# A change to a kernel

A Trainium2 kernel in Tile. Each change is traced through the code before it is run; then its result is given, and at the end why.

## The inputs

From the reference program:

~~~python
D_MODEL = 1024
BATCH = 1
SEQ = 256
DEPTH = 1
MEM_LEN = 256
DA_HEADS = 8
DA_DK = D_MODEL // (2 * DA_HEADS)
DA_DV = 2 * DA_DK
Q_BLOCK = 128
RET_HEADS = 4
RET_DV = D_MODEL // RET_HEADS
RET_DK = RET_DV // 2
RET_CHUNK = 128
MEM_HEADS = 4
MEM_DH = D_MODEL // MEM_HEADS
N_BRANCH = 3
BRANCH_W = D_MODEL
N_GROUPS = 4
EXPERTS_PER_GROUP = 4
N_EXPERTS = N_GROUPS * EXPERTS_PER_GROUP
EXPERT_TOPK = 2
D_FF_EXPERT = D_MODEL // 2
DEEPNORM_ALPHA = (2.0 * DEPTH) ** 0.25
DEEPNORM_BETA = (8.0 * DEPTH) ** -0.25
EPS = 1e-5
SPLIT_SIZES = (DA_HEADS * 2 * DA_DK, DA_HEADS * 2 * DA_DK, DA_HEADS * DA_DV,
               RET_HEADS * RET_DK, RET_HEADS * RET_DK, RET_HEADS * RET_DV, RET_HEADS * RET_DV,
               MEM_HEADS * MEM_DH, N_BRANCH * D_MODEL)
SPLIT_POINTS = tuple(int(v) for v in np.cumsum(SPLIT_SIZES)[:-1])
IN_WIDTH = int(sum(SPLIT_SIZES))
VALUE_SLOTS = (2, 5)
kernel_name = 'hybrid_diffattn_retention_memxattn_hmoe_deepnorm'
~~~

The reference program's inputs, by name, type and shape:

~~~text
x: float32 [1, 256, 1024]
mem: float32 [1, 256, 1024]
w_in: float32 [1, 1024, 10240]
b_gate: float32 [1, 3072]
w_mem_kv: float32 [1, 1024, 2048]
da_lambda: float32 [1, 4, 64]
da_norm_g: float32 [1, 128]
ret_gn_g: float32 [1, 1024]
ret_gn_b: float32 [1, 1024]
w_branch: float32 [1, 3, 1024, 1024]
w_o: float32 [1, 1024, 1024]
ln1_g: float32 [1, 1024]
ln1_b: float32 [1, 1024]
w_rg: float32 [1, 1024, 4]
b_rg: float32 [1, 4]
w_re: float32 [1, 1024, 16]
b_re: float32 [1, 16]
w1: float32 [1, 16, 1024, 512]
w3: float32 [1, 16, 1024, 512]
w2: float32 [1, 16, 512, 1024]
ln2_g: float32 [1, 1024]
ln2_b: float32 [1, 1024]
~~~

## The kernel

This version passes the check below. Parts that the changes do not touch are left out, as marked.

~~~python
import math
from contextlib import ExitStack
import concourse.bass as bass
import concourse.tile as tile
from concourse import mybir
from concourse._compat import with_exitstack
from concourse.masks import make_identity
F32 = mybir.dt.float32
F32R = mybir.dt.float32r
BF16 = mybir.dt.bfloat16
I32 = mybir.dt.int32
AF = mybir.ActivationFunctionType
OP = mybir.AluOpType
AX = mybir.AxisListType
PSUM = bass.MemoryType.PSUM
T, D = 256, 1024
KC = D // 128
NT = T // 128
ALPHA = 2.0 ** 0.25
EPS = 1e-5
LAM0 = 0.2
DA_H, RET_H, MEM_H = 8, 4, 4
NE = 16
FF = 512
SLOTS = 64
BIG = 1e30
RAW_BUFS = 8
HL_BUFS = 4
MEM_AT = (0, 1, 1, 2, 3, 5, 6, 7)
DA_AT = (0, 1, 2, 3, 5, 6, 7, 8, 10)
RET_AT = (0, 1, 2, 4)
AHEAD = (6,) * 16
SEL = 8
RW = (3, 4, 5)
G0 = (0, 1, 2, 3, 4, 5, 6, 7)
LO = 1
POOL = (0, 1, 4, 6)
GATHER = (10, 13, 17, 21, 25, 28, 32, 34)
BACK = (37, 40, 45, 50)
BACK0 = (48, 50, 52, 56)
TURN = 2
TURN1 = 4
PROD1 = 5
PROD = 3
SCAT = 3
ROWS = (4, 4, 19, 22)
SPREAD = (6, 9, 18, 21)
FINE = 16
HOT = (0, 10)
WARM = (8, 8, 28)
FALLBACK = True
class Weights:
    def __init__(self, nc, pools, halves, plain=(), pieces={}):
        self.nc = nc
        self.raw_p, self.hl_p, self.region = pools
# ... lines 56 to 60 left out
        self.raw, self.hl, self.where = {}, {}, {}
# ... lines 62 to 67 left out
    def load(self, where=None, parts=1):
        if self.loaded == len(self.halves) or (where is not None and where not in self.lent):
            return
        i = self.loaded
        parts = self.pieces.get(i, parts)
        if where is None:
            t = self.raw_p.tile([128, 4, 512], F32, name="raw")
        else:
            t = self.region(where, [128, 4, 512], name="lraw")
        for v, src in self.halves[i]:
            d = v(t)
            n = src.shape[1]
            s = max(1, n // parts)
            for k in range(0, n, s):
                self.nc.sync.dma_start(d[:, k:k + s], src[:, k:k + s])
        self.raw[i], self.where[i] = t, where
        self.loaded += 1
    def lend(self, where):
        self.lent.add(where)
        self.load(where)
    def take_back(self, where):
        self.lent.discard(where)
    def free(self, i):
        del self.raw[i]
        self.load(self.where[i])
    def view(self, j):
        return self.raw[j // 2][:, 2 * (j % 2):2 * (j % 2) + 2, :]
    def copy(self, limit):
        while self.copied < min(self.n, self.done + self.reach) and len(self.hl) < limit and self.copied // 2 in self.raw:
            j = self.copied
            self.copied += 1
            if j // 2 in self.plain:
                continue
            hi = self.hl_p.tile([128, 2, 512], F32R, name="hi")
            lo = self.hl_p.tile([128, 2, 512], F32R, name="lo")
            self.nc.scalar.copy(hi, self.view(j))
            self.hl[j] = (hi, lo)
    def rest(self, count):
        while self.ready < self.copied and count > 0:
            j = self.ready
            self.ready += 1
            if j // 2 in self.plain:
                continue
            count -= 1
            hi, lo = self.hl[j]
            eng = self.nc.gpsimd if j in self.pool else self.nc.vector
            eng.tensor_sub(lo, self.view(j), hi)
            if j % 2 == 1:
                self.free(j // 2)
    def fill(self, limit):
        self.rest(self.n)
        while True:
            c = self.copied
            self.copy(min(limit, len(self.hl) + 1))
            self.rest(self.n)
            if self.copied == c:
                return
    def parts(self, j):
        return (self.view(j),) if j // 2 in self.plain else self.hl[j]
    def used(self, j):
        self.done = j + 1
        if j // 2 in self.plain:
            if j % 2 == 1:
                self.free(j // 2)
        else:
            del self.hl[j]
def half_views(w):
    v = w.rearrange("(k p) n -> p k n", p=128)
    n = v.shape[1]
    return [[(lambda t: t, v[:, i:i + 4, :])] for i in range(0, n, 4)]
def down_halves(w2):
    v = w2.rearrange("(k p) n -> p k n", p=128)
    return [[(lambda t: t.rearrange("p (k m) n -> p k (m n)", m=2), v[:, i:i + 2, :])] for i in range(0, 4, 2)]
@with_exitstack
def tile_block(
# ... lines 143 to 151 left out
    w_branch: bass.AP,
    w_o: bass.AP,
    ln: bass.AP,
    w_r: bass.AP,
    b_r: bass.AP,
    w1: bass.AP,
    w3: bass.AP,
    w2: bass.AP,
    out: bass.AP,
):
    nc = tc.nc
    ctx.enter_context(tc.manual_schedule())
    consts = ctx.enter_context(tc.tile_pool(name="consts", bufs=1))
    reg = ctx.enter_context(tc.tile_pool(name="reg", bufs=1))
    raw_p = ctx.enter_context(tc.tile_pool(name="rawp", bufs=RAW_BUFS))
    hl_p = ctx.enter_context(tc.tile_pool(name="hlp", bufs=HL_BUFS))
    work = ctx.enter_context(tc.tile_pool(name="work", bufs=2))
    tags = {"mp": ("wA", 2), "row1": ("wA", 2), "row3": ("wB", 2), "sig": ("wB", 2), "mpT": ("wB", 2), "daT": ("wC", 2),
            "dao": ("wC", 2), "daa": ("wD", 2)}
    def temp(shape, name, dt=F32):
        tag, bufs = tags[name]
        return work.tile(shape, dt, name=name, tag=tag, bufs=bufs)
    small = ctx.enter_context(tc.tile_pool(name="small", bufs=2))
    psum = ctx.enter_context(tc.tile_pool(name="psum", bufs=4, space=PSUM))
    def region(i, shape, dt=F32, name="r"):
        return reg.tile(shape, dt, name=f"{name}_{i}", tag=f"R{i}")
    def bank(tag, shape, bufs=4):
        t = psum.tile([128, 512], F32, name=tag, tag=tag, bufs=bufs)
        if shape is None:
            return t
        a, b = shape
        return t.rearrange("p (a b) -> p a b", a=a)
# ... lines 184 to 187 left out
    def block(w, c0):
        return half_views(w[:, c0:c0 + 512])
    def add(kind, g, src, c0):
        names.append((kind, g))
        halves.extend(block(src, c0))
# ... lines 193 to 226 left out
    W = Weights(nc, (raw_p, hl_p, region), halves, plain, {len(halves) - i: 2 for i in range(1, FINE)})
    cols_t = consts.tile([128, 24 + 8 + 8 + 1 + 16], F32, name="cols_t")
    mraw = raw_p.tile([128, KC, T], F32, name="raw")
# ... lines 230 to 235 left out
    xraw = raw_p.tile([128, KC, T], F32, name="raw")
# ... lines 237 to 241 left out
    nc.scalar.dma_start(lam_t, bass.AP(tensor=da_lambda.tensor, offset=da_lambda.offset, ap=[[0, 128], [1, 256]]))
    def split_to(hi, lo, src, step):
        n = src.shape[1]
        for k in range(0, n, step):
            nc.scalar.copy(hi[:, k:k + step], src[:, k:k + step])
            nc.vector.tensor_sub(lo[:, k:k + step], src[:, k:k + step], hi[:, k:k + step])
    junk = consts.tile([128, 128], F32, name="junk")
# ... lines 249 to 265 left out
    ident = consts.tile([128, 128], F32, name="ident")
    make_identity(nc, ident)
    dist = reg.tile([128, 384], F32, name="dist", tag="dist")
# ... lines 269 to 276 left out
    decay = reg.tile([128, RET_H, 256], F32, name="decay", tag="sel")
    for h in range(RET_H):
        nc.scalar.activation(decay[:, h, :], rel, AF.Exp, scale=math.log(1.0 - 2.0 ** (-5.0 - h)))
    before = consts.tile([128, 128], BF16, name="before")
# ... lines 281 to 283 left out
    ones = consts.tile([128, 128], BF16, name="ones")
    nc.gpsimd.memset(ones, 1.0)
    lower = consts.tile([128, 4, 4], F32, name="lower")
# ... lines 287 to 289 left out
    mhalf = consts.tile([128, 2], F32, name="mhalf")
    nc.gpsimd.memset(mhalf, -0.5)
    slot1 = consts.tile([128, SLOTS], F32, name="slot1")
    nc.gpsimd.iota(slot1, pattern=[[1, SLOTS]], base=1, channel_multiplier=0, allow_small_or_imprecise_dtypes=True)
    lprod = temp([128, 2, 64], "daT")
    nc.vector.tensor_mul(lprod, lam_t[:, 0:4:2, :], lam_t[:, 1:4:2, :])
    lsum = small.tile([128, 2], F32, name="lsum", bufs=1)
    nc.vector.reduce_sum(lsum, lprod, axis=AX.X)
    lexp = small.tile([128, 2], F32, name="lexp", bufs=1)
    nc.scalar.activation(lexp, lsum, AF.Exp)
    neglam = consts.tile([128, 1], F32, name="neglam")
    nc.vector.tensor_sub(neglam, lexp[:, 1:2], lexp[:, 0:1])
    nc.vector.tensor_scalar(neglam, neglam, -LAM0, None, op0=OP.add)
    mm = {}
    def stationary(j, first, hi, lo, ah, al, k0):
        if first:
            mm[j // 4] = [bank("mm", (2, 256)) for _ in range(2)]
        for kk in range(2):
            k = k0 + kk
            for c in range(4):
                p = mm[j // 4][c // 2][:, c % 2, :]
                cs = slice(c * 128, c * 128 + 128)
                for i, (w, a) in enumerate(((hi, ah), (hi, al), (lo, ah))):
                    nc.tensor.matmul(p, w[:, kk, cs], a[:, k, :], start=(k == 0 and i == 0 and c % 2 == 0),
                                     stop=(k == KC - 1 and i == 2), skip_group_check=True)
    def moving(j, first, hi, lo, ah, al, k0):
        if first:
            mm[j // 4] = [bank("mm", None) for _ in range(2)]
        for kk in range(2):
            k = k0 + kk
            for t in range(NT):
                p = mm[j // 4][t]
                ts = slice(t * 128, t * 128 + 128)
                for i, (w, a) in enumerate(((hi, ah), (lo, ah), (hi, al))):
                    nc.tensor.matmul(p, a[:, k, ts], w[:, kk, :], start=(k == 0 and i == 0),
                                     stop=(k == KC - 1 and i == 2))
    R = {}
    R["mk"] = region(4, [128, KC, T], name="mk")
    R["mq"] = region(6, [128, KC, T], name="mq")
    R["mv"] = region(5, [128, NT, D], name="mv")
    def copy_out(dst, src, scale, eng):
        if eng == 0:
            nc.scalar.activation(dst, src, AF.Copy, scale=scale)
        elif scale == 1.0:
            nc.vector.tensor_copy(dst, src)
        else:
            nc.vector.tensor_scalar(dst, src, scale, None, op0=OP.mult)
    def evac_T(key, g, banks, scale):
        for i, p in enumerate(banks):
            c = 4 * g + 2 * i
            copy_out(R[key][:, c:c + 2, :], p, scale, i)
    def evac_rows(key, g, banks):
        for t, p in enumerate(banks):
            copy_out(R[key][:, t, 512 * g:512 * g + 512], p, 1.0, t)
# ... lines 344 to 352 left out
        elif kind in ("mv", "dv", "rv"):
# ... lines 354 to 383 left out
    def at(slot, f, *a):
        side.setdefault(slot, []).append((f, a))
    def rsqrt_eps(dst, src, scale=1.0):
        nc.vector.tensor_scalar(dst, src, scale, EPS, op0=OP.mult, op1=OP.add)
        nc.gpsimd.tensor_tensor(dst, dst, mhalf[:, 0:dst.shape[1]], op=OP.pow)
    M = {}
    def mem_scores(h, t):
        if t == 0:
            M[h, "s"] = bank("sd", (2, 256))
        for i in range(2):
            nc.tensor.matmul(M[h, "s"][:, t, :], R["mq"][:, 2 * h + i, t * 128:t * 128 + 128],
                             R["mk"][:, 2 * h + i, :], start=(i == 0), stop=(i == 1))
    def mem_max(h):
        s = M[h, "s"]
        st = M[h, "st"] = small.tile([128, 4, 2], F32, name="mst")
        nc.vector.reduce_max(st[:, 0, :], s, axis=AX.X)
        nc.vector.tensor_scalar(st[:, 1, :], st[:, 0, :], -1.0, None, op0=OP.mult)
    def mem_exp(h):
        s, st = M.pop((h, "s")), M[h, "st"]
        p = M[h, "p"] = temp([128, 2, 256], "mp")
        for t in range(NT):
            nc.scalar.activation(p[:, t, :], s[:, t, :], AF.Exp, bias=st[:, 1, t:t + 1], accum_out=st[:, 2, t:t + 1])
    def mem_norm(h):
        p, st = M[h, "p"], M.pop((h, "st"))
        nc.vector.reciprocal(st[:, 3, :], st[:, 2, :])
        for t in range(NT):
            nc.vector.tensor_scalar(p[:, t, :], p[:, t, :], st[:, 3, t:t + 1], None, op0=OP.mult)
    def mem_transpose(h):
        p = M.pop((h, "p"))
        b = bank("sd", (2, 256))
        for m in range(2):
            for t in range(NT):
                nc.tensor.transpose(b[:, m, t * 128:t * 128 + 128], p[:, t, m * 128:m * 128 + 128], ident)
        pT = temp([128, 2, 256], "mpT")
        nc.scalar.copy(pT, b)
        M[h, "pT"] = pT
    def mem_av(h, e):
        if e == 0:
            M[h, "y"] = bank("sd", (2, 256))
        for m in range(2):
            c = 256 * h + 128 * e
            nc.tensor.matmul(M[h, "y"][:, e, :], R["mv"][:, m, c:c + 128], M[h, "pT"][:, m, :],
                             start=(m == 0), stop=(m == 1))
        if e == 1:
            y = M.pop((h, "y"))
            if h == 0:
                R["ym"] = region(7, [128, KC, T], name="ym")
            nc.vector.tensor_copy(R["ym"][:, 2 * h:2 * h + 2, :], y)
    A = {}
# ... lines 433 to 447 left out
    def da_max(h):
        z = A[h, "z"]
        st = A[h, "st"] = small.tile([128, 4, 4], F32, name="dst")
        nc.vector.reduce_max(st[:, 0, 0:2], z[:, :, 0:256], axis=AX.X)
        nc.vector.reduce_max(st[:, 0, 2:4], z[:, :, 256:384], axis=AX.X)
        nc.vector.tensor_scalar(st[:, 1, :], st[:, 0, :], -1.0, None, op0=OP.mult)
    def da_exp(h):
        z, st = A[h, "z"], A[h, "st"]
        for i in range(4):
            ks = slice(0, 256) if i < 2 else slice(256, 384)
            nc.scalar.activation(z[:, i % 2, ks], z[:, i % 2, ks], AF.Exp, bias=st[:, 1, i:i + 1],
                                 accum_out=st[:, 2, i:i + 1])
    def da_combine(h):
        z, st = A.pop((h, "z")), A.pop((h, "st"))
        nc.vector.reciprocal(st[:, 3, :], st[:, 2, :])
        nc.vector.tensor_scalar(st[:, 0, 0:4:2], st[:, 3, 1:4:2], neglam, None, op0=OP.mult)
        a = temp([128, 384], "daa")
        for t, ks in ((0, slice(0, 256)), (1, slice(256, 384))):
            nc.vector.tensor_scalar(a[:, ks], z[:, 1, ks], st[:, 0, 2 * t:2 * t + 1], None, op0=OP.mult)
            nc.vector.scalar_tensor_tensor(a[:, ks], z[:, 0, ks], st[:, 3, 2 * t:2 * t + 1], a[:, ks],
                                           op0=OP.mult, op1=OP.add)
        A[h, "a"] = a
    def da_transpose(h):
        a = A.pop((h, "a"))
        b = bank("sd", None)
        for i in range(3):
            nc.tensor.transpose(b[:, i * 128:i * 128 + 128], a[:, i * 128:i * 128 + 128], ident)
        aT = temp([128, 384], "daT")
        nc.scalar.copy(aT, b[:, 0:384])
        A[h, "aT"] = aT
    def da_av(h):
        aT = A.pop((h, "aT"))
        vs = slice(128 * h, 128 * h + 128)
        b = bank("sd", None)
        nc.tensor.matmul(b[:, 0:128], aT[:, 256:384], R["dv"][:, 0, vs], start=True, stop=True)
        for m in range(2):
            nc.tensor.matmul(b[:, 128:256], aT[:, 128 * m:128 * m + 128], R["dv"][:, m, vs], start=(m == 0),
                             stop=(m == 1))
        st = small.tile([128, 2], F32, name="dss")
        for t in range(NT):
            nc.scalar.activation(junk, b[:, 128 * t:128 * t + 128], AF.Square, accum_out=st[:, t:t + 1])
        A[h, "av"], A[h, "ss"] = b, st
    def da_rms(h):
        rs = A[h, "rs"] = small.tile([128, 2], F32, name="drs")
        rsqrt_eps(rs, A.pop((h, "ss")), 1.0 / 128)
    def da_scale(h):
        b, rs = A.pop((h, "av")), A.pop((h, "rs"))
        o = A[h, "o"] = temp([128, 2, 128], "dao")
        for t in range(NT):
            nc.vector.tensor_scalar(o[:, t, :], b[:, 128 * t:128 * t + 128], rs[:, t:t + 1], None, op0=OP.mult)
    def da_out(h):
        o = A.pop((h, "o"))
        b = bank("sd", None)
        for t in range(NT):
            nc.tensor.transpose(b[:, 128 * t:128 * t + 128], o[:, t, :], ident)
        if h == 0:
            R["yd"] = region(6, [128, KC, T], name="yd")
        nc.vector.tensor_scalar(R["yd"][:, h, :], b[:, 0:256], cols_t[:, 40:41], 1.0 - LAM0, op0=OP.mult, op1=OP.mult)
    G = {}
    def ret_scores(h):
        b = bank("sd", None)
        nc.tensor.matmul(b[:, 0:256], R["rk"][:, h, 0:128], R["rq"][:, h, :], start=True, stop=True)
        nc.tensor.matmul(b[:, 256:384], R["rk"][:, h, 128:256], R["rq"][:, h, 128:256], start=True, stop=True)
        s = temp([128, 384], "daa")
        nc.vector.tensor_mul(s[:, 0:256], b[:, 0:256], decay[:, h, :])
        nc.vector.tensor_mul(s[:, 256:384], b[:, 256:384], decay[:, h, 0:128])
        G[h, "s"] = s
    def ret_av(h):
# ... lines 516 to 521 left out
        mv = G[h, "mv"] = small.tile([128, 2, 2], F32, name="bnm")
        rs = G[h, "rs"] = small.tile([128, 2], F32, name="bnr")
        for t in range(NT):
            bs = small.tile([128, 6], F32, name="bns")
# ... lines 526 to 529 left out
    def ret_norm(h):
        b, mv, rs = G.pop((h, "av")), G.pop((h, "mv")), G.pop((h, "rs"))
        o = G[h, "o"] = temp([128, 2, 256], "mp")
        for t in range(NT):
            nc.vector.tensor_scalar(o[:, t, :], b[:, t, :], mv[:, t, 0:1], rs[:, t:t + 1], op0=OP.subtract,
                                    op1=OP.mult)
    def ret_out(h):
        o = G.pop((h, "o"))
        b = bank("sd", (2, 256))
        for e in range(2):
            for t in range(NT):
                nc.tensor.transpose(b[:, e, t * 128:t * 128 + 128], o[:, t, e * 128:e * 128 + 128], ident)
        if h == 0:
            R["yr"] = region(7, [128, KC, T], name="yr")
        for e in range(2):
            c = 2 * h + e
            nc.scalar.activation(R["yr"][:, c, :], b[:, e, :], AF.Identity, scale=cols_t[:, 24 + c:25 + c],
                                 bias=cols_t[:, 32 + c:33 + c])
    def late_loads():
        R["xt"] = region(5, [128, NT, D], name="xt")
        nc.gpsimd.dma_start(R["xt"], x[0].rearrange("(t p) d -> p t d", p=128))
        R["ln1"] = region(4, [128, 2, D], name="ln1")
        nc.gpsimd.dma_start(R["ln1"], bass.AP(tensor=ln.tensor, offset=ln.offset, ap=[[0, 128], [1, 2 * D]]))
        R["wr"] = temp([128, KC, 20], "daa")
        nc.gpsimd.dma_start(R["wr"], w_r.rearrange("(k p) n -> p k n", p=128))
        t = reg.tile([128, 384], F32, name="route", tag="dist")
        R["wrg"] = t[:, 0:320].rearrange("p (k a n) -> p k a n", k=KC, a=2)
        R["wsum"] = t[:, 320:360].rearrange("p (a n) -> p a n", a=2)
        R["br"] = t[:, 360:380]
        nc.gpsimd.dma_start(R["br"], bass.AP(tensor=b_r.tensor, offset=b_r.offset, ap=[[0, 128], [1, 20]]))
    def router_scale():
        wrg = R["wrg"]
        for n in range(2):
            c = 41 + 8 * n
            nc.vector.tensor_mul(wrg[:, :, n, :], R["wr"], cols_t[:, c:c + 8, None].to_broadcast([128, KC, 20]))
    def router_sums():
        b = bank("sd", None)
        nc.gpsimd.memset(junk, 1.0)
        for k in range(KC):
            nc.tensor.matmul(b[:, 0:40], junk, R["wrg"][:, k].rearrange("p a n -> p (a n)"), start=(k == 0),
                             stop=(k == KC - 1))
        wsum = R["wsum"]
        nc.vector.tensor_copy(wsum, b[:, 0:40].rearrange("p (a n) -> p a n", a=2))
        nc.vector.tensor_add(wsum[:, 1, :], wsum[:, 1, :], R["br"])
    slot = {}
    for gi, (kind, g) in enumerate(names):
        slot[kind, g] = 4 * gi
    def done(kind, g):
        return slot[kind, g] + 4
# ... lines 579 to 594 left out
    def split_y(key, k):
        if k == 0:
            R["fh"] = region(8, [128, KC, T], F32R, name="fh")
            R["fl"] = region(9, [128, KC, T], F32R, name="fl")
        src = R[key]
        nc.scalar.copy(R["fh"][:, k:k + 2, :], src[:, k:k + 2, :])
        nc.vector.tensor_sub(R["fl"][:, k:k + 2, :], src[:, k:k + 2, :], R["fh"][:, k:k + 2, :])
    for key, b in (("ym", "b2"), ("yd", "b0"), ("yr", "b1")):
# ... lines 603 to 622 left out
    for j in range(nproj):
        kind, g = names[j // 4]
        first = j % 4 == 0
# ... lines 626 to 628 left out
        if kind[0] == "m" and kind != "mq":
            ah, al = mh, ml
        elif kind[0] == "b":
            ah, al = R["fh"], R["fl"]
        else:
            ah, al = xh, xl
        f = moving if kind in ("mv", "dv", "rv") else stationary
        f(j, first, hi, lo, ah, al, 2 * (j % 4))
        W.used(j)
        if j % 4 == 3:
            evac(kind, g, mm.pop(j // 4))
        W.fill(HL_BUFS)
        for fn, a in side.pop(j, []):
            fn(*a)
    assert not side
    xt, ln1, wrg, wsum = R["xt"], R["ln1"], R["wrg"], R["wsum"]
    W.pool = [nproj + 8 + i for i in POOL]
    z = [[bank("mm", None) for _ in range(2)] for _ in range(NT)]
    x1 = region(6, [128, NT, D], name="x1")
    x1h = region(8, [128, NT, D], F32R, "x1h")
    x1l = region(9, [128, NT, D], F32R, "x1l")
    preT = region(2, [128, KC, T], name="preT")
    L = small.tile([128, NT, 20], F32, name="L", bufs=1)
    def wo_mm(i, t):
        hi, lo = W.parts(nproj + i)
        hf = (i // 2) % 2
        for kk in range(2):
            k = 4 * (i // 4) + 2 * (i % 2) + kk
            ts = slice(t * 128, t * 128 + 128)
            for n, (w, a) in enumerate(((hi, R["oh"]), (lo, R["oh"]), (hi, R["ol"]))):
                nc.tensor.matmul(z[t][hf], a[:, k, ts], w[:, kk, :], start=(k == 0 and n == 0),
                                 stop=(k == KC - 1 and n == 2))
    def ln_stats(src, prep=None):
        st = small.tile([128, 2, 6], F32, name="lnst")
        mv = small.tile([128, 2], F32, name="lnmv")
        rs = small.tile([128, 1], F32, name="lnrs")
        for h in range(2):
            if prep:
                prep(h)
            nc.vector.bn_stats(st[:, h, :], src[h])
        nc.vector.bn_aggr(mv, st)
        rsqrt_eps(rs, mv[:, 1:2])
        return mv, rs
    def halves_of(a):
        return [a[:, 0:512], a[:, 512:1024]]
    def ln1_stats(t):
        v = halves_of(xt[:, t])
        return ln_stats(v, lambda h: nc.vector.scalar_tensor_tensor(v[h], v[h], ALPHA, z[t][h], op0=OP.mult, op1=OP.add))
    lb = [None, None]
    def pre_T(t, h):
        b = bank("sd", (4, 128))
        for i in range(4):
            k = 4 * h + i
            nc.tensor.transpose(b[:, i, :], xt[:, t, k * 128:k * 128 + 128], ident)
        nc.scalar.copy(preT[:, 4 * h:4 * h + 4, t * 128:t * 128 + 128], b)
    def raw_logits(t, h):
        if h == 0:
            lb[t] = bank("sd", None)
        for k in range(4 * h, 4 * h + 4):
            nc.tensor.matmul(lb[t][:, 0:20], preT[:, k, t * 128:t * 128 + 128], wrg[:, k, 0, :], start=(k == 0),
                             stop=(k == KC - 1))
    def logits(t, mv, rs):
        nrs = small.tile([128, 1], F32, name="nrs")
        nc.vector.tensor_scalar(nrs, rs, -1.0, None, op0=OP.mult)
        q = small.tile([128, 20], F32, name="lq")
        nc.vector.scalar_tensor_tensor(q, wsum[:, 0, :], mv[:, 0:1], lb[t][:, 0:20], op0=OP.mult, op1=OP.subtract)
        nc.vector.scalar_tensor_tensor(L[:, t, :], q, nrs, wsum[:, 1, :], op0=OP.mult, op1=OP.add)
    def warm(n):
        wp = bank("sd", None)
        for i in range(n):
            nc.tensor.matmul(wp[:, 0:128], ones, ones, start=True, stop=True)
    nc.scalar.activation(junk[:, 0:1], cols_t[:, 0:1], AF.Exp)
    nc.vector.tensor_scalar(junk, ident, ALPHA, None, op0=OP.mult)
    for i in range(4):
        for t in range(NT):
            wo_mm(i, t)
        W.used(nproj + i)
        W.fill(HL_BUFS)
    for r in (3, 10, 7):
        W.lend(r)
    W.take_back(3)
    for i in range(4, 8):
        wo_mm(i, 0)
    g1, b1 = halves_of(ln1[:, 0]), halves_of(ln1[:, 1])
    s0 = ln1_stats(0)
    d, v = halves_of(x1[:, 0]), halves_of(xt[:, 0])
    for h in range(2):
        nc.vector.scalar_tensor_tensor(d[h], v[h], s0[0][:, 0:1], g1[h], op0=OP.subtract, op1=OP.mult)
    for h in range(2):
        nc.vector.scalar_tensor_tensor(d[h], d[h], s0[1], b1[h], op0=OP.mult, op1=OP.add)
    for i in range(4, 8):
        wo_mm(i, 1)
        W.used(nproj + i)
        if i == 5:
            pre_T(0, 0)
        elif i == 6:
            pre_T(0, 1)
            raw_logits(0, 0)
        if i < 6:
            W.copy(HL_BUFS)
            W.rest(1)
    W.lend(0)
    W.lend(1)
    raw_logits(0, 1)
    def x1_parts(t, h, eng):
        hs = slice(512 * h, 512 * h + 512)
        nc.scalar.copy(x1h[:, t, hs], x1[:, t, hs])
        if eng:
            eng.tensor_sub(x1l[:, t, hs], x1[:, t, hs], x1h[:, t, hs])
    x1_parts(0, 0, None)
    x1_parts(0, 1, nc.gpsimd)
    W.copy(3)
    s1 = ln1_stats(1)
    logits(0, *s0)
    nc.vector.tensor_sub(x1l[:, 0, 0:512], x1[:, 0, 0:512], x1h[:, 0, 0:512])
    acc = [None, None]
    def acc_init(t):
        acc[t] = [bank("mm", None) for _ in range(2)]
        for h in range(2):
            nc.tensor.matmul(acc[t][h], junk, x1[:, t, 512 * h:512 * h + 512], start=True, stop=True)
    pre_T(1, 0)
    warm(WARM[0])
    pre_T(1, 1)
    raw_logits(1, 0)
    raw_logits(1, 1)
    acc_init(0)
    shift1 = small.tile([128, 1], F32, name="shift")
    nc.vector.scalar_tensor_tensor(shift1, s1[0][:, 0:1], -1.0, s1[1], op0=OP.mult, op1=OP.mult)
    d, v = halves_of(x1[:, 1]), halves_of(xt[:, 1])
    nc.scalar.activation(d[0], v[0], AF.Identity, scale=s1[1], bias=shift1)
    nc.vector.scalar_tensor_tensor(d[1], v[1], s1[0][:, 0:1], g1[1], op0=OP.subtract, op1=OP.mult)
    logits(1, *s1)
    nc.gpsimd.tensor_mul(d[0], d[0], g1[0])
    nc.gpsimd.tensor_add(d[0], d[0], b1[0])
    W.copy(HL_BUFS)
    x1_parts(1, 0, nc.gpsimd)
    warm(WARM[1])
    def st_tile(shape, name, dt=F32):
        return small.tile(shape, dt, name=name, bufs=1)
    Lg = L.rearrange("p t (g i) -> p (t g) i", i=4)
    vi = Lg[:, :, :, None].to_broadcast([128, 10, 4, 4])
    vj = Lg[:, :, None, :].to_broadcast([128, 10, 4, 4])
    gt = temp([128, 10, 4, 4], "daT")
    eq = temp([128, 10, 4, 4], "daa")
    nc.vector.tensor_tensor(eq, vj, vi, op=OP.is_equal)
    nc.vector.tensor_tensor(gt, vj, vi, op=OP.is_gt)
    nc.vector.tensor_mul(eq, eq, lower[:, None, :, :].to_broadcast([128, 10, 4, 4]))
    nc.vector.tensor_add(gt, gt, eq)
    rank = st_tile([128, NT, 5, 4], "rank")
# ... lines 778 to 792 left out
    place = consts.tile([128, NT, NE], F32, name="place")
    nc.vector.scalar_tensor_tensor(place, pb[:, 0:32].rearrange("p (t e) -> p t e", t=NT), 1.0, Af, op0=OP.add,
                                   op1=OP.mult)
    counts = consts.tile([128, NE + 1], I32, name="counts")
    cnt_f = st_tile([128, NE + 1], "cnt_f")
    nc.vector.tensor_copy(cnt_f[:, 0:NE], pb[:, 32:48])
    Q = {}
# ... lines 800 to 808 left out
        of = Q["o"] = o.rearrange("p n t g e -> p n t (g e)")
# ... lines 810 to 816 left out
        nc.vector.reduce_sum(top, ev, axis=AX.X)
# ... lines 818 to 820 left out
    def weights_2():
        nc.vector.reduce_max(cnt_f[:, NE:], cnt_f[:, 0:NE], axis=AX.X)
        gsum = st_tile([128, NT], "gsum")
        nc.vector.reduce_sum(gsum, Q["gex"], axis=AX.X)
        nc.vector.tensor_copy(counts, cnt_f)
        den = st_tile([128, NT], "den")
        nc.vector.scalar_tensor_tensor(den, Q["e2"], 1.0, gsum, op0=OP.add, op1=OP.mult)
        cc = Q["cc"] = st_tile([128, 2, NT], "cc")
        nc.vector.reciprocal(cc[:, 0], den)
        nc.vector.tensor_mul(cc[:, 1], cc[:, 0], Q["e2"])
    def weights_3():
        nc.scalar.activation(junk[:, 0:1], cols_t[:, 0:1], AF.Silu)
        of, ev, cc = Q["o"], Q["ev"], Q["cc"]
        for n in range(2):
            nc.vector.tensor_mul(ev[:, n], of[:, n], cc[:, n, :, None].to_broadcast([128, NT, 16]))
        nc.vector.tensor_add(ev[:, 0], ev[:, 0], ev[:, 1])
        Cw = Q["Cw"] = late_t[:, 128:192].rearrange("p (t e n) -> p t e n", t=NT, e=NE)
        nc.vector.tensor_copy(Cw[:, :, :, 0], ev[:, 0])
        nc.vector.tensor_sub(Cw[:, :, :, 1], ev[:, 0], Cw[:, :, :, 0])
    B = {}
    def batch_select(key, entries):
        s = reg.tile([128, NT, 4, 2, SLOTS], F32R, name="sel", tag="sel")
        if entries[0][0] != entries[1][0]:
            e0 = entries[0][0]
            for t in range(NT):
                nc.vector.tensor_tensor(s[:, t, :, 0, :], slot1[:, None, :].to_broadcast([128, 4, SLOTS]),
                                        place[:, t, e0:e0 + 4, None].to_broadcast([128, 4, SLOTS]), op=OP.is_equal)
        else:
            for i, (e, base) in enumerate(entries):
                q = small.tile([128, NT], F32, name="plc")
                nc.vector.tensor_scalar(q, place[:, :, e], -float(base), None, op0=OP.add)
                nc.vector.tensor_tensor(s[:, :, i, 0, :], slot1[:, None, :].to_broadcast([128, NT, SLOTS]),
                                        q[:, :, None].to_broadcast([128, NT, SLOTS]), op=OP.is_equal)
        B[key, "S"] = s
    pair_regions = (2, 4, 3)
    def batch_gather(key, i):
        if (key, "xg", 0) not in B:
            for n in range(2):
                r = pair_regions[(2 * key + n) % 3]
                B[key, "xg", n] = region(r, [128, KC, 2, 2, SLOTS], F32R, "xg")
        k0, part = 2 * (i // 2), i % 2
        src = x1l if part else x1h
        s = B[key, "S"]
        b = bank("sd", (2, 256))
        for kk in range(2):
            k = k0 + kk
            for t in range(NT):
                nc.tensor.matmul(b[:, kk, :], src[:, t, k * 128:k * 128 + 128], s[:, t, :, 0, :], start=(t == 0),
                                 stop=(t == 1))
        v = b.rearrange("p k (e s) -> p k e s", e=4)
        for n in range(2):
            dst = B[key, "xg", n][:, k0:k0 + 2, :, part, :]
            if key == 0 and n == 1 and i in G0:
                nc.vector.tensor_copy(dst, v[:, :, 2 * n:2 * n + 2, :])
            else:
                nc.scalar.copy(dst, v[:, :, 2 * n:2 * n + 2, :])
    c_ring = st_tile([128, 8], "cring")
    def batch_dup(key):
        for t in range(NT):
            nc.gpsimd.tensor_copy(B[key, "S"][:, t, :, 1, :], B[key, "S"][:, t, :, 0, :])
    def batch_back(key, i, e):
        s = B[key, "S"].rearrange("p t e a s -> p t e (a s)")
        b = bank("sd", None)
        for t in range(NT):
            nc.tensor.matmul(b[:, t * 128:t * 128 + 128], s[:, t, i, :], ident_r, start=True, stop=True)
        for t in range(NT):
            nc.tensor.matmul(b[:, 256:258], s[:, t, i, :], Q["Cw"][:, t, e, :], start=(t == 0), stop=(t == 1))
        B[key, "ST", i] = E["st"][:, 4 * (key % 2) + i, :]
        nc.scalar.copy(B[key, "ST", i], b[:, 0:256])
        n = 4 * (key % 2) + i
        B[key, "c", i] = c_ring[:, n:n + 1]
        nc.vector.reduce_sum(B[key, "c", i], b[:, 256:258], axis=AX.X)
    y_ring = region(5, [128, 2, 2, 512], F32R, "y")
    E = {"ny": 0}
    def up(wq, j0, key, i, r, n, extra=None):
        p = bank("sd", None)
        for q in range(4):
            ws = wq.parts(j0 + q)
            for kk in range(2):
                k = 2 * q + kk
                a = B[key, "xg", i // 2][:, k, i % 2].rearrange("p a s -> p (a s)")
                for m, w in enumerate(ws):
                    nc.tensor.matmul(p, a, w[:, kk, :], start=(k == 0 and m == 0), stop=(k == KC - 1 and m == 1))
            wq.used(j0 + q)
            if q == 3:
                low = temp([128, 512], "mpT")
                nc.scalar.copy(low[64:128], p[64:128])
                nc.vector.tensor_add(r[64 * n:64 * n + 64], p[0:64], low[64:128])
            if extra:
                extra(q)
            wq.fill(HL_BUFS)
    def hidden(r):
        hm = temp([128, 4, SLOTS], "daa")
        h = {}
        def turn():
            p = h["p"] = bank("sd", (4, 128))
            for f in range(4):
                nc.tensor.transpose(p[:, f, :], r[:, f * 128:f * 128 + 128], ident)
        def gate():
            sh = h["sh"] = temp([128, 4, SLOTS], "dao")
            nc.scalar.activation(sh, h["p"][:, :, 0:SLOTS], AF.Silu)
        def product():
            nc.vector.tensor_mul(hm, h["sh"], h["p"][:, :, SLOTS:128])
        return hm, turn, gate, product
    def down(wq, j0, hm, c, extra=None):
        y = y_ring[:, E["ny"] % 2]
        E["ny"] += 1
        p = bank("sd", None)
        for k in range(4):
            w, = wq.parts(j0 + k)
            for m in range(2):
                nc.tensor.matmul(p[64 * m:64 * m + 64, :], hm[:, k], w[:, m, :], start=k == 0, stop=k == 3,
                                 skip_group_check=True)
            wq.used(j0 + k)
            if k == 3:
                nc.scalar.activation(y[:, 0], p, AF.Copy, scale=c)
                nc.vector.scalar_tensor_tensor(y[:, 1], p, c, y[:, 0], op0=OP.mult, op1=OP.subtract)
            if extra:
                extra(k)
            wq.fill(HL_BUFS)
        return y
    def scatter(y, st, ts=(0, 1), wide=False):
        order = [(t, n) for n in range(2) for t in ts] if wide else [(t, n) for t in ts for n in range(2)]
        for t, n in order:
            for m in range(2):
                rs = slice(64 * m, 64 * m + 64)
                nc.tensor.matmul(acc[t][m], st[rs, t * 128:t * 128 + 128], y[rs, n, :], start=False, stop=True,
                                 skip_group_check=True)
    late = {}
    def when(e, s, f, *a):
        late.setdefault(12 * e + s, []).append((f, a))
    def pieces(e, s0):
        def f(q):
            for fn, a in late.pop(12 * e + s0 + q, []):
                fn(*a)
        return f
    for b in range(4):
        first = 4 * b - 4
        if b:
            when(first, SEL, batch_select, b, [(4 * b + i, 0) for i in range(4)])
            for i, n in enumerate(GATHER):
                when(first, n, batch_gather, b, i)
            when(first, 30, batch_dup, b)
        for i in range(4):
            when(first, (BACK if b else BACK0)[i], batch_back, b, i, 4 * b + i)
    batch_select(0, [(i, 0) for i in range(4)])
    nc.vector.scalar_tensor_tensor(d[1], d[1], s1[1], b1[1], op0=OP.mult, op1=OP.add)
    x1_parts(1, 1, nc.vector)
    for i in (0, 2, 1, 3):
        batch_gather(0, i)
    W.rest(LO)
    for i in (4, 6, 5, 7):
        batch_gather(0, i)
    late_t = reg.tile([128, 384], F32R, name="late", tag="dist")
    ident_r = late_t[:, 0:128]
    nc.gpsimd.tensor_copy(ident_r, ident)
    nc.gpsimd.memset(late_t[:, 192:320].bitcast(F32), 1.0)
    batch_dup(0)
    W.fill(HL_BUFS)
    for s, f in zip(RW, (weights_1, weights_2, weights_3)):
        when(-1, s, f)
    j = nproj + 8
    def last_init():
        acc_init(1)
        E["st"] = region(6, [128, 8, T], F32R, "st")
    rows = {}
    def load_row(i):
        rows[i] = temp([1, 512], ("row1", "row3")[i % 2])
        nc.gpsimd.dma_start(rows[i], bass.AP(tensor=ln.tensor, offset=ln.offset + 2 * D + 512 * i, ap=[[1, 1], [1, 512]]))
    def spread(i):
        b = bank("sd", None)
        nc.tensor.matmul(b, late_t[0:1, 192:320].bitcast(F32), rows[i], start=True, stop=True)
        nc.scalar.copy(ln2.rearrange("p a (b n) -> p (a b) n", b=2)[:, i, :], b)
    r = temp([128, 512], "mp")
    up(W, j, 0, 0, r, 0, pieces(-1, 0))
    last_init()
    up(W, j + 4, 0, 0, r, 1, pieces(-1, 4))
    j += 8
    hm, turn, gate, product = hidden(r)
    prev = None
    for e in range(NE):
        W.reach = AHEAD[e]
        last = e + 1 == NE
        if e == 10:
            for i, q in enumerate(ROWS):
                when(e, q, load_row, i)
        if e == 11:
            ln2 = region(3, [128, 2, D], name="ln2")
            for i, q in enumerate(SPREAD):
                when(e, q, spread, i)
        if not last:
            when(e, TURN, turn)
            when(e, PROD, gate)
            when(e, PROD, product)
            if prev:
                when(e, SCAT, scatter, *prev)
            n = (e + 1) // 4, (e + 1) % 4
            r = temp([128, 512], "mp")
            up(W, j, *n, r, 0, pieces(e, 0))
            j += 4
        else:
            warm(HOT[1])
        mid = hm
        if e + 2 == NE:
            up(W, j, *n, r, 1, pieces(e, 8))
            j += 4
            hm, turn, gate, product = hidden(r)
            when(e, TURN1, turn)
            when(e, PROD1, gate)
            when(e, PROD1, product)
        y = down(W, j, mid, B[e // 4, "c", e % 4], pieces(e, 4))
        j += 4
        before, prev = prev, (y, B[e // 4, "ST", e % 4])
        if e + 2 < NE:
            up(W, j, *n, r, 1, pieces(e, 8))
            j += 4
            hm, turn, gate, product = hidden(r)
    scatter(*before)
    scatter(*prev, wide=True)
    assert j == W.n and not late
    if FALLBACK:
        most = nc.values_load(counts[0:1, NE:NE + 1], min_val=0, max_val=T)
        with tc.If(most > SLOTS, preferred_fallthrough_block=False):
            for e in range(NE):
                cnt = nc.values_load(counts[0:1, e:e + 1], min_val=0, max_val=T)
                with tc.If(cnt > SLOTS, preferred_fallthrough_block=False):
                    key = 6 + 3 * e
                    batch_select(key, [(e, SLOTS * i) for i in range(4)])
                    batch_dup(key)
                    for i in range(8):
                        batch_gather(key, i)
                    for i in range(4):
                        batch_back(key, i, e)
                    for i in range(1, 4):
                        wq = Weights(nc, (raw_p, hl_p, region), ups[e] + downs[e], (4, 5))
                        for _ in range(RAW_BUFS):
                            wq.load()
                        wq.fill(HL_BUFS)
                        r = temp([128, 512], "mp")
                        up(wq, 0, key, i, r, 0)
                        up(wq, 4, key, i, r, 1)
                        hm, turn, gate, product = hidden(r)
# ... lines 1063 to 1065 left out
                        y = down(wq, 8, hm, B[key, "c", i])
                        scatter(y, B[key, "ST", i])
    f = region(8, [128, NT, D], name="f")
    def shift(mv, rs):
        d = small.tile([128, 1], F32, name="shift")
        nc.vector.scalar_tensor_tensor(d, mv[:, 0:1], -1.0, rs, op0=OP.mult, op1=OP.mult)
        return d
    def norm(t, h, rs, d):
        nc.scalar.activation(acc[t][h], acc[t][h], AF.Identity, scale=rs, bias=d)
    def scale(t, h, eng):
        hs = slice(512 * h, 512 * h + 512)
        nc.vector.tensor_mul(f[:, t, hs], acc[t][h], ln2[:, 0, hs])
        eng.tensor_add(f[:, t, hs], f[:, t, hs], ln2[:, 1, hs])
        nc.sync.dma_start(out[0, 128 * t:128 * t + 128, hs], f[:, t, hs])
    D0 = []
    s0 = ln_stats(acc[0])
    s1 = ln_stats(acc[1], lambda h: D0.append(shift(*s0)) if h == 1 else None)
# ... lines 1083 to 1091 left out
def kernel(**inputs):
# ... lines 1093 to 1100 left out
    ln = np.concatenate([v["ln1_g"], v["ln1_b"], v["ln2_g"], v["ln2_b"]], axis=0)
# ... lines 1102 to 1108 left out
    for name, a in feeds.items():
        a = np.ascontiguousarray(a)
        arrays[f"in_{name}_dram"] = a
        args.append(nc.dram_tensor(f"in_{name}_dram", a.shape, mybir.dt.from_np(a.dtype), kind="ExternalInput").ap())
    args.append(nc.dram_tensor("out_0_dram", (1, T, D), F32, kind="ExternalOutput").ap())
# ... lines 1114 to 1118 left out
~~~

## The check

Each version is built for the chip and then run in the instruction-level simulator with its race detector on. The run must end, and the outputs must be finite and agree with the reference within bounds. A version can fail by a data race, a semaphore race, a deadlock, NaN or inf, wrong values, a read of memory that it has not written, or a refusal by the build. The simulator fills memory that was never written with NaN and refuses most reads of bytes that still belong to an earlier tile. Tile gives a tile its slot at its first write; tiles of one tag take their slots in the order in which the code first writes them, while other ready work may be reordered; a deadlock over slots is found when the kernel is built.

## Change 1, to the kernel above

~~~diff
--- before.py
+++ after.py
@@ -166,7 +166,7 @@
     raw_p = ctx.enter_context(tc.tile_pool(name="rawp", bufs=RAW_BUFS))
     hl_p = ctx.enter_context(tc.tile_pool(name="hlp", bufs=HL_BUFS))
     work = ctx.enter_context(tc.tile_pool(name="work", bufs=2))
-    tags = {"mp": ("wA", 2), "row1": ("wA", 2), "row3": ("wB", 2), "sig": ("wB", 2), "mpT": ("wB", 2), "daT": ("wC", 2),
+    tags = {"mp": ("wA", 2), "row3": ("wB", 2), "sig": ("wB", 2), "mpT": ("wB", 2), "daT": ("wC", 2),
             "dao": ("wC", 2), "daa": ("wD", 2)}
     def temp(shape, name, dt=F32):
         tag, bufs = tags[name]
@@ -644,7 +644,7 @@
     xt, ln1, wrg, wsum = R["xt"], R["ln1"], R["wrg"], R["wsum"]
     W.pool = [nproj + 8 + i for i in POOL]
     z = [[bank("mm", None) for _ in range(2)] for _ in range(NT)]
-    x1 = region(6, [128, NT, D], name="x1")
+    x1 = xt
     x1h = region(8, [128, NT, D], F32R, "x1h")
     x1l = region(9, [128, NT, D], F32R, "x1l")
     preT = region(2, [128, KC, T], name="preT")
@@ -704,29 +704,30 @@
             wo_mm(i, t)
         W.used(nproj + i)
         W.fill(HL_BUFS)
-    for r in (3, 10, 7):
+    for r in (3, 10, 7, 6):
         W.lend(r)
     W.take_back(3)
     for i in range(4, 8):
         wo_mm(i, 0)
     g1, b1 = halves_of(ln1[:, 0]), halves_of(ln1[:, 1])
     s0 = ln1_stats(0)
-    d, v = halves_of(x1[:, 0]), halves_of(xt[:, 0])
-    for h in range(2):
-        nc.vector.scalar_tensor_tensor(d[h], v[h], s0[0][:, 0:1], g1[h], op0=OP.subtract, op1=OP.mult)
-    for h in range(2):
-        nc.vector.scalar_tensor_tensor(d[h], d[h], s0[1], b1[h], op0=OP.mult, op1=OP.add)
+    d = halves_of(x1[:, 0])
     for i in range(4, 8):
         wo_mm(i, 1)
         W.used(nproj + i)
-        if i == 5:
+        if i == 4:
             pre_T(0, 0)
-        elif i == 6:
+        elif i == 5:
             pre_T(0, 1)
             raw_logits(0, 0)
         if i < 6:
             W.copy(HL_BUFS)
             W.rest(1)
+        if i == 5:
+            for h in range(2):
+                nc.vector.scalar_tensor_tensor(d[h], d[h], s0[0][:, 0:1], g1[h], op0=OP.subtract, op1=OP.mult)
+            for h in range(2):
+                nc.vector.scalar_tensor_tensor(d[h], d[h], s0[1], b1[h], op0=OP.mult, op1=OP.add)
     W.lend(0)
     W.lend(1)
     raw_logits(0, 1)
@@ -754,9 +755,9 @@
     acc_init(0)
     shift1 = small.tile([128, 1], F32, name="shift")
     nc.vector.scalar_tensor_tensor(shift1, s1[0][:, 0:1], -1.0, s1[1], op0=OP.mult, op1=OP.mult)
-    d, v = halves_of(x1[:, 1]), halves_of(xt[:, 1])
-    nc.scalar.activation(d[0], v[0], AF.Identity, scale=s1[1], bias=shift1)
-    nc.vector.scalar_tensor_tensor(d[1], v[1], s1[0][:, 0:1], g1[1], op0=OP.subtract, op1=OP.mult)
+    d = halves_of(x1[:, 1])
+    nc.scalar.activation(d[0], d[0], AF.Identity, scale=s1[1], bias=shift1)
+    nc.vector.scalar_tensor_tensor(d[1], d[1], s1[0][:, 0:1], g1[1], op0=OP.subtract, op1=OP.mult)
     logits(1, *s1)
     nc.gpsimd.tensor_mul(d[0], d[0], g1[0])
     nc.gpsimd.tensor_add(d[0], d[0], b1[0])
@@ -838,18 +839,19 @@
         nc.vector.tensor_copy(Cw[:, :, :, 0], ev[:, 0])
         nc.vector.tensor_sub(Cw[:, :, :, 1], ev[:, 0], Cw[:, :, :, 0])
     B = {}
+    E = {"ny": 0, "sel": reg.tile([128, 1024], F32R, name="sel", tag="sel")}
     def batch_select(key, entries):
-        s = reg.tile([128, NT, 4, 2, SLOTS], F32R, name="sel", tag="sel")
+        s = E["sel"][:, 0:512].rearrange("p (t i s) -> p t i s", t=NT, i=4)
         if entries[0][0] != entries[1][0]:
             e0 = entries[0][0]
             for t in range(NT):
-                nc.vector.tensor_tensor(s[:, t, :, 0, :], slot1[:, None, :].to_broadcast([128, 4, SLOTS]),
+                nc.vector.tensor_tensor(s[:, t], slot1[:, None, :].to_broadcast([128, 4, SLOTS]),
                                         place[:, t, e0:e0 + 4, None].to_broadcast([128, 4, SLOTS]), op=OP.is_equal)
         else:
             for i, (e, base) in enumerate(entries):
                 q = small.tile([128, NT], F32, name="plc")
                 nc.vector.tensor_scalar(q, place[:, :, e], -float(base), None, op0=OP.add)
-                nc.vector.tensor_tensor(s[:, :, i, 0, :], slot1[:, None, :].to_broadcast([128, NT, SLOTS]),
+                nc.vector.tensor_tensor(s[:, :, i], slot1[:, None, :].to_broadcast([128, NT, SLOTS]),
                                         q[:, :, None].to_broadcast([128, NT, SLOTS]), op=OP.is_equal)
         B[key, "S"] = s
     pair_regions = (2, 4, 3)
@@ -865,7 +867,7 @@
         for kk in range(2):
             k = k0 + kk
             for t in range(NT):
-                nc.tensor.matmul(b[:, kk, :], src[:, t, k * 128:k * 128 + 128], s[:, t, :, 0, :], start=(t == 0),
+                nc.tensor.matmul(b[:, kk, :], src[:, t, k * 128:k * 128 + 128], s[:, t], start=(t == 0),
                                  stop=(t == 1))
         v = b.rearrange("p k (e s) -> p k e s", e=4)
         for n in range(2):
@@ -874,24 +876,20 @@
                 nc.vector.tensor_copy(dst, v[:, :, 2 * n:2 * n + 2, :])
             else:
                 nc.scalar.copy(dst, v[:, :, 2 * n:2 * n + 2, :])
-    c_ring = st_tile([128, 8], "cring")
-    def batch_dup(key):
-        for t in range(NT):
-            nc.gpsimd.tensor_copy(B[key, "S"][:, t, :, 1, :], B[key, "S"][:, t, :, 0, :])
+    c_ring = st_tile([128, 4], "cring")
     def batch_back(key, i, e):
-        s = B[key, "S"].rearrange("p t e a s -> p t e (a s)")
         b = bank("sd", None)
         for t in range(NT):
-            nc.tensor.matmul(b[:, t * 128:t * 128 + 128], s[:, t, i, :], ident_r, start=True, stop=True)
-        for t in range(NT):
-            nc.tensor.matmul(b[:, 256:258], s[:, t, i, :], Q["Cw"][:, t, e, :], start=(t == 0), stop=(t == 1))
-        B[key, "ST", i] = E["st"][:, 4 * (key % 2) + i, :]
-        nc.scalar.copy(B[key, "ST", i], b[:, 0:256])
-        n = 4 * (key % 2) + i
-        B[key, "c", i] = c_ring[:, n:n + 1]
-        nc.vector.reduce_sum(B[key, "c", i], b[:, 256:258], axis=AX.X)
-    y_ring = region(5, [128, 2, 2, 512], F32R, "y")
-    E = {"ny": 0}
+            s = B[key, "S"][:, t, i, :]
+            nc.tensor.matmul(b[0:64, t * 128:t * 128 + 128], s, ident_r, start=True, stop=True)
+            nc.tensor.matmul(b[0:64, 256 + 2 * t:258 + 2 * t], s, Q["Cw"][:, t, e, :], start=True, stop=True)
+        st = E["sel"][:, 512:1024] if i < 2 else E["st"]
+        st = B[key, "ST", i] = st[:, 256 * (i % 2):256 * (i % 2) + 256]
+        c = B[key, "c", i] = c_ring[:, i:i + 1]
+        for m in range(2):
+            rs = slice(64 * m, 64 * m + 64)
+            nc.scalar.copy(st[rs], b[0:64, 0:256])
+            nc.vector.reduce_sum(c[rs], b[0:64, 256:260], axis=AX.X)
     def up(wq, j0, key, i, r, n, extra=None):
         p = bank("sd", None)
         for q in range(4):
@@ -923,7 +921,9 @@
             nc.vector.tensor_mul(hm, h["sh"], h["p"][:, :, SLOTS:128])
         return hm, turn, gate, product
     def down(wq, j0, hm, c, extra=None):
-        y = y_ring[:, E["ny"] % 2]
+        if "y" not in E:
+            E["y"] = region(5, [128, 2, 2, 512], F32R, "y")
+        y = E["y"][:, E["ny"] % 2]
         E["ny"] += 1
         p = bank("sd", None)
         for k in range(4):
@@ -960,7 +960,6 @@
             when(first, SEL, batch_select, b, [(4 * b + i, 0) for i in range(4)])
             for i, n in enumerate(GATHER):
                 when(first, n, batch_gather, b, i)
-            when(first, 30, batch_dup, b)
         for i in range(4):
             when(first, (BACK if b else BACK0)[i], batch_back, b, i, 4 * b + i)
     batch_select(0, [(i, 0) for i in range(4)])
@@ -975,25 +974,22 @@
     ident_r = late_t[:, 0:128]
     nc.gpsimd.tensor_copy(ident_r, ident)
     nc.gpsimd.memset(late_t[:, 192:320].bitcast(F32), 1.0)
-    batch_dup(0)
     W.fill(HL_BUFS)
     for s, f in zip(RW, (weights_1, weights_2, weights_3)):
         when(-1, s, f)
     j = nproj + 8
-    def last_init():
-        acc_init(1)
-        E["st"] = region(6, [128, 8, T], F32R, "st")
     rows = {}
     def load_row(i):
-        rows[i] = temp([1, 512], ("row1", "row3")[i % 2])
+        rows[i] = temp([1, 512], "row3")
         nc.gpsimd.dma_start(rows[i], bass.AP(tensor=ln.tensor, offset=ln.offset + 2 * D + 512 * i, ap=[[1, 1], [1, 512]]))
     def spread(i):
         b = bank("sd", None)
         nc.tensor.matmul(b, late_t[0:1, 192:320].bitcast(F32), rows[i], start=True, stop=True)
         nc.scalar.copy(ln2.rearrange("p a (b n) -> p (a b) n", b=2)[:, i, :], b)
     r = temp([128, 512], "mp")
+    E["st"] = temp([128, 512], "mp", F32R)
     up(W, j, 0, 0, r, 0, pieces(-1, 0))
-    last_init()
+    acc_init(1)
     up(W, j + 4, 0, 0, r, 1, pieces(-1, 4))
     j += 8
     hm, turn, gate, product = hidden(r)
@@ -1015,7 +1011,6 @@
             if prev:
                 when(e, SCAT, scatter, *prev)
             n = (e + 1) // 4, (e + 1) % 4
-            r = temp([128, 512], "mp")
             up(W, j, *n, r, 0, pieces(e, 0))
             j += 4
         else:
@@ -1046,7 +1041,6 @@
                 with tc.If(cnt > SLOTS, preferred_fallthrough_block=False):
                     key = 6 + 3 * e
                     batch_select(key, [(e, SLOTS * i) for i in range(4)])
-                    batch_dup(key)
                     for i in range(8):
                         batch_gather(key, i)
                     for i in range(4):
@@ -1056,7 +1050,6 @@
                         for _ in range(RAW_BUFS):
                             wq.load()
                         wq.fill(HL_BUFS)
-                        r = temp([128, 512], "mp")
                         up(wq, 0, key, i, r, 0)
                         up(wq, 4, key, i, r, 1)
                         hm, turn, gate, product = hidden(r)
~~~

### Trace

1. Hunks in order.
- `tags`: the name "row1" goes. "row3", "sig" and "mpT" share wB, 2 slots of 2 KiB.
- `x1 = xt`: LN1 output is written in place in region 5, and region 6 is freed.
- Region 6 joins the lent regions. `pre_T(0, *)` moves to i = 4 and 5, and the tile-0 LN1 writes move after them.
- Tile-1 LN1 works in place.
- `E["sel"]`: one tile of 1024 columns; selection in 0:512, transposed selections i < 2 in 512:1024.
- `batch_gather` reads `s[:, t]`; `batch_dup` goes; `c_ring` has 4 columns; `batch_back` computes 64 rows and copies them to both partition halves.
- `E["y"]` (region 5) is created at the first `down`.
- `last_init` goes; `E["st"]` is an "mp" tile, the second wA slot; `r` is created once.
- `load_row` always uses "row3".
- The fallback drops its dup and its `r`.

2. In-place x1, tile 0. Does anything need raw xt after it is overwritten? `ln1_stats(0)` writes the residual sum into xt, and `pre_T(0, 0)` and `pre_T(0, 1)` transpose it at i = 4 and 5. The `scalar_tensor_tensor(d[h], d[h], ...)` lines follow in code at i = 5. The logits read `preT`, not xt. Closed by `if i == 5:` standing after both transposes.

3. Tile 1: `pre_T(1, 0)` and `pre_T(1, 1)` precede `nc.scalar.activation(d[0], d[0], ...)`. Statistics come earlier still, from `s1 = ln1_stats(1)`. Input and output are the same elements at equal steps, so no shifted overlap arises. Closed.

4. Region 5 then holds x1 until `acc_init(1)` after the first `up`. `E["y"]` is first written in `down(e=0)`, later in code. No reader of xt follows `acc_init(1)`. Closed. Region 6 held yd, whose last printed reader is `split_y`, before the w_o phase; a lent raw is 4·512·4 = 8 KiB, the size of yd. Closed.

5. Selection tile. Does `batch_select(1)` destroy S for block 0 too early? It is at slot 8 of e = 0. `batch_back(0, 3)` is at 12·(-4)+56 = 8, the same slot, but it is registered in the b = 0 trip, earlier in the list, and `pieces` runs the list in order. Block 2: select at 12·4+8, while `batch_back(1, 3)` is at 12·0+50 = 12·4+2. Earlier, so closed. `Cw` exists from `weights_3` at (-1, 5), before slot 0 of e = 0.

6. `batch_back` operands: the output is `b[0:64, ...]`, 64 columns stationary, with `ident_r` moving. Bank columns used are 0:256 and 256:260, disjoint. Each group is a lone start=True matmul, so clearing bits of its neighbours loses no data (the Trainium skill's PSUM page: bits are cleared, not data). The copies to partitions 64:128 read PSUM and write SBUF at partition 64, on ScalarE and VectorE, which may read PSUM. One input each, so no clash of quadrants between inputs.

7. Transposed selections have 4 places now, not 8. When is each overwritten against its last scatter? Expert e is scattered at slot 3 of e+1 (`when(e, SCAT, scatter, *prev)`). BACK = 37, 40, 45, 50 from first = 4b-4.
- i = 0: written at e = 4b-1 slot 1; old expert 4b-4 scattered at 4b-3. Fine.
- i = 1: 4b-1 slot 4; old scattered at 4b-2. Fine.
- i = 2: 4b-1 slot 9; old scattered at 4b-1 slot 3. Fine.
- i = 3: 50 = 4·12+2, so e = 4b slot 2; old expert 4b-1 is scattered at e = 4b slot 3.
So for b = 1 `batch_back(1, 3)` replaces `E["st"][:, 256:512]` at 12·4+2, and the scatter of expert 3 at 12·4+3 reads expert 7's matrix. Experts 3, 7 and 11 go to wrong rows. This is a wrong-value fault on every schedule that reaches it, since dependencies follow code order. `c` is safe: `down(3)` read it earlier.

8. Single `r`. At e = 4, `turn` at slot 2 transposes r; the next write `nc.vector.tensor_add(r[64 * n...` comes at q == 3, after it. At e = 14, the `up(..., r, 1)` precedes `turn` at slot 4. Closed by `if q == 3:` and TURN = 2. wA: r and `E["st"]` fill both slots, and no other printed "mp" request follows. Closed.

9. wB. Requests from e = 10: `low = temp([128, 512], "mpT")` at q == 3 of every `up`, and rows. ROWS = (4, 4, 19, 22): rows 0 and 1 are both loaded at slot 4 of e = 10. Both now take wB, hence both of its slots. Formerly row 0 was in wA and left wB one slot. Their readers are `spread(0)` at e = 11 slot 6 and `spread(1)` at e = 11 slot 9.
Does any `low` come between? Yes: `up(W, j, *n, r, 1, pieces(e, 8))` of e = 10 writes one at its q == 3, and `up(..., r, 0, pieces(11, 0))` another. The first needs a slot that only `spread(0)`, a later TensorE matmul, releases.

10. Can TensorE reach `spread(0)` while ScalarE sits at that `low` copy? Call the quarters of e = 10's second `up` j0..j0+3. After q = 2, `fill` holds at most HL_BUFS = 4 pairs: j0+3 to j0+6. The pair j0+7 is copied by `wq.fill` after q == 3, so its `nc.scalar.copy(hi, ...)` comes after the `low` copy on ScalarE. The `up` of e = 11 at q = 3 needs j0+7, and `spread(0)` is in the following `down`, later on TensorE.
The cycle is: `low` copy waits for `spread(0)`; `spread(0)` stands behind matmuls with j0+7; their hi stands behind `low`. ScalarE is strict FIFO by the Trainium skill, and `tc.manual_schedule()` points to code order on each engine. Even a `spread` moved earlier would need an "sd" bank requested after those of the intervening calls.

11. Row 2 and row 3 at e = 11 slots 7 and 10 ask for wB again, behind the same blocked `low`. They add nothing new.

12. Weighing. Two faults. The slot cycle in wB is met when the kernel is built, before any value exists. The overwritten selection matrix would give wrong rows for experts 3, 7 and 11 if the build somehow moved work around the cycle. The forecast is that the build stops with a deadlock over the wB slots; wrong values are the fallback if scheduling escapes it.

Verdict before the run: it deadlocks (chance of passing: 2 in 100).

### Result

The version deadlocked.

~~~text
DeadlockException: Deadlock detected!
Tile mpT_6235 (needed by I-6236, InstTensorCopy from kernel.py::905) is waiting for a slot of tag 'wB' of pool 'work' (bufs=2); all of that tag's slots are held by row3_6161, row3_6163.
Tile raw_6242 (needed by I-6243, InstDMACopy from kernel.py::82) is waiting for a slot of tag 'raw' (without tag= or offset=, a tile's tag is its name) of pool 'rawp' (bufs=8); all of that tag's slots are held by raw_5932, raw_5962, raw_6016, raw_6027, raw_6040, raw_6095, raw_6184, raw_6213.
If the tiles on a line above must be live at the same time, raise bufs= for their tag or give some of them another tag.
  line 1107, in kernel: with tile.TileContext(nc) as tc:
~~~

## Trying a fix

Steps 9 and 10 found it: mpT_6235 is `low`, and row3_6161 and row3_6163 are rows 0 and 1, holding both wB slots; raw_6242 waits downstream. Loads need staggering, one row live at once. Step 7's hidden overwrite needs `batch_back(b, 3)` after the slot-3 scatter.

~~~diff
--- before.py
+++ after.py
@@ -37,5 +37,5 @@
 POOL = (0, 1, 4, 6)
 GATHER = (10, 13, 17, 21, 25, 28, 32, 34)
-BACK = (37, 40, 45, 50)
+BACK = (37, 40, 45, 52)
 BACK0 = (48, 50, 52, 56)
 TURN = 2
@@ -44,5 +44,5 @@
 PROD = 3
 SCAT = 3
-ROWS = (4, 4, 19, 22)
+ROWS = (4, 19, 22, 31)
 SPREAD = (6, 9, 18, 21)
 FINE = 16
~~~

Rows now load at offsets 4, 19, 22 and 31 and are spread at 18, 21, 30 and 33, so one row lives at a time and `low` keeps a wB slot. Offset 52 is slot 4 of e = 4b: after the scatter at slot 3, before the next `batch_select` at slot 8 and before `down(4b+3)`. Space is unchanged. The remaining risk is a fault beyond the old deadlock, such as in the new half-bank copies. Chance of passing: 85 in 100.

The patched version passed the check.

The run confirms that the wB cycle is gone and that both edits together meet the check; the patched version was not run on a chip. The patch cures the fault and keeps the change whole. It gives up the early joint load of rows 0 and 1: rows 1 and 3 are now requested two slots before their spreads. No run tested `BACK` alone, so the wrong values that it mends were never shown.

## Why change 1 failed

Two slots of one tag serve only two live tiles, and tiles of one tag are first written in code order: a third request deadlocks when the work that would free a slot must itself wait for the third tile. Here `low` asked while rows 0 and 1 held both slots, and both spreads stood behind work that needs `low`. The message names the waiting tile and the two holders.

Before the change, rows 0 and 2 sat in wA through "row1". Row 1 left wB a free slot for `low`, and row 3 came at slot 10 of e = 11, after `spread(1)`.

The second rule, which the deadlock did not involve: a ring place may be rewritten only after its last scatter in code order.

On a chip. The build stops while the instructions are being ordered, so no program exists and nothing reaches a chip.

The trace in hindsight. Steps 9 and 10 decided it. One slip, in step 9: "a slot that only `spread(0)`" releases. Two rows hold the slots, so `spread(1)` at slot 9 frees one too; both stand behind the same work. Step 10's cycle through j0+7 holds on a recount, but a shorter one exists: `turn` at slot 2 of e = 11 reads the r that `low` feeds, ahead of `spread(0)` on TensorE. Its remark about code order per engine, and its closing sentence on the "sd" bank, are inferences that the message does not test. Step 7 recounts: 48b + 2 against a scatter at 48b + 3, for experts 3, 7 and 11. The patched version has 52, slot 4, so the rewrite now follows the scatter.

To carry over. When a tile name is moved to another tag, count the tag's live tiles between each tile's first write and its last reader, and check whether another request of that tag falls inside and must finish before that reader can run.
